# A change to a kernel

A Trainium2 kernel in raw Bass. Each change is traced through the code before it is run; then its result is given, and at the end why.

## The inputs

From the reference program:

~~~python
D_MODEL = 1024
BATCH = 1
SEQ = 512
DEPTH = 1
DEC_BATCH = 8
DEC_SEQ = 8
PAST_LEN = 2048
PAGE_SIZE = 128
HEAD_DIM = 64
D_ATTN = D_MODEL // 2
N_HEADS = D_ATTN // HEAD_DIM
N_KV_HEADS = N_HEADS // 4
GQA_GROUP = N_HEADS // N_KV_HEADS
KV_DIM = N_KV_HEADS * HEAD_DIM
N_BRANCH = 3
CMP_LEN = 32
CMP_STRIDE = 16
CMP_HIDDEN = HEAD_DIM
SEL_BLOCK = 64
N_SEL = 16
WINDOW = 512
ROT_DIM = HEAD_DIM // 4
ROPE_THETA = 500000.0
D_CONV = D_MODEL - D_ATTN
CONV_W = 3
D_MIX = D_ATTN + D_CONV
D_FF = ((8 * D_MODEL + 3 * 256 - 1) // (3 * 256)) * 256
N_IN = D_ATTN + 2 * N_BRANCH * KV_DIM + N_BRANCH * N_HEADS + 3 * D_CONV
Q_BLOCK = 64
EPS = 1e-6
NEG_INF = -1e30
SEL_BONUS = 1e3
kernel_name = 'hymba_nsa_shortconv_adaln_step'
~~~

The reference program's inputs, by name, type and shape:

~~~text
x_prompt: float32 [1, 512, 1024]
x_sample: float32 [8, 8, 1024]
cache_k_cmp: float32 [1, 160, 128, 2, 64]
cache_v_cmp: float32 [1, 160, 128, 2, 64]
cache_k_slc: float32 [1, 160, 128, 2, 64]
cache_v_slc: float32 [1, 160, 128, 2, 64]
state_k_win: float32 [1, 8, 512, 2, 64]
state_v_win: float32 [1, 8, 512, 2, 64]
state_conv: float32 [1, 8, 2, 512]
page_table: int32 [8, 16]
c_prompt: float32 [1, 1024]
c_sample: float32 [8, 1024]
w_ada: float32 [1, 1024, 6144]
b_ada: float32 [1, 6144]
ln1_g: float32 [1, 1024]
w_in: float32 [1, 1024, 2840]
q_norm_g: float32 [1, 64]
k_norm_g: float32 [1, 3, 64]
pe_cmp: float32 [1, 32, 64]
w_ck1: float32 [1, 2048, 64]
w_ck2: float32 [1, 64, 64]
w_cv1: float32 [1, 2048, 64]
w_cv2: float32 [1, 64, 64]
w_conv: float32 [1, 3, 512]
attn_out_g: float32 [1, 512]
conv_out_g: float32 [1, 512]
w_o: float32 [1, 1024, 1024]
ln2_g: float32 [1, 1024]
w_gu: float32 [1, 1024, 5632]
w_down: float32 [1, 2816, 1024]
~~~

## The kernel

This version passes the check below. Parts that the changes do not touch are left out, as marked.

~~~python
from contextlib import ExitStack
import concourse.bass as bass
import numpy as np
from concourse import mybir
ALU = mybir.AluOpType
ACT = mybir.ActivationFunctionType
AX = mybir.AxisListType.X
F32 = mybir.dt.float32
F32R = mybir.dt.float32r
I32 = mybir.dt.int32
U32 = mybir.dt.uint32
D = 1024
SEQ, NB, NQ = 512, 8, 8
TS = NB * NQ
TOK = SEQ + TS
HALF = TOK // 2
# ... lines 17 to 21 left out
PNC = PCH - 1
NF = 2816
NFT = NF // 128
# ... lines 25 to 30 left out
WR = 4
CR = 4
TM = [128, 128, 128, 128, TS]
WIDE = TOK + TS
DN_ORDER = (4, 0, 1, 2, 3)
DN_KC = ((0, 1, 2, 3, 4, 5), (4, 3, 2, 1, 0, 5))
KEPT = NFT + 6
TQ, TKC, TVC, TKS, TVS, TKW, TVW, TG, TEND = 0, 512, 640, 768, 896, 1024, 1152, 1280, 1304
C_ID, C_P8, C_ROPE, C_ROPEC, C_CAUS, C_CMB, C_CM01, C_NEW, C_WIN, C_OVL, C_TRI, C_ONE, C_END = np.cumsum(
    [0, 128, 8, 80, 16, 512, 124, 124, 256, 512, 32, 900, 128]).tolist()
# ... lines 41 to 54 stand in the diff
NST = len(STEPS)
FIRST = [[s for s in range(NST) if STEPS[s][0] == t][0] for t in range(4)] + [NST]
# ... lines 57 to 89 left out
    for gp in range(4):
# ... lines 91 to 101 left out
def plan_banks():
# ... lines 103 to 139 left out
    pairs = len(ring)
# ... lines 141 to 144 left out
    for gp in range(4):
# ... lines 146 to 179 left out
    before = len(ring)
    ring += [("wo", 0, 0), ("wo", 0, 1), ("oT", 4), ("ss", 3)]
    ring += [("wo", 0, t) for t in range(2, 5)]
    for t in range(6):
        if t < 5:
# ... lines 185 to 196 stand in the diff
                        (ring[:pairs], (0, 1, 2, 3, 4, 5)), (ring[pairs:before], (0, 1, 2, 3, 4)),
                        (low_ring, (0, 1, 2, 3, 4)), (extra, (5,)),
                        (ring[before:], (0, 1, 2, 3, 4, 5)), (wide, (6, 7))) + tuple(([k], (b,)) for k, b in last):
# ... lines 200 to 213 left out
def decoder_kernel(nc, a, o):
    at = plan_banks()
    chunks = plan_weights()
    chunk_of = {k: i for i, (k, _) in enumerate(chunks)}
    with ExitStack() as ctx:
        place = {}
        def sb(name, cols, dt=F32, parts=128):
# ... lines 221 to 232 left out
        hT = hbuf[:, :].rearrange("p (k n) -> p k n", k=8)
# ... lines 234 to 242 left out
        wch = wring[:, :].rearrange("p (r k n) -> p r k n", r=WR, k=4)
        arena = sb("arena", NFT * TOK)
        actT = arena[:, :].rearrange("p (i n) -> p i n", i=NFT)
        cring = arena[:, 0:CR * 2048].rearrange("p (r n) -> p r n", r=CR)
        xin = [arena[:, c:c + D] for c in (2048, 3072, 5120, 6144, 7168)]
        xnb = arena[:, 0:2048].rearrange("p (s n) -> p s n", s=2)
# ... lines 249 to 266 left out
        m1s, c11s, m5s = ([uvT[:, HALF * i:HALF * i + HALF] for i in z] for z in ((0, 1), (2, 3), (4, 5)))
# ... lines 268 to 305 left out
        small = sb("small", 256)
# ... lines 307 to 322 left out
        ident = cst[:, C_ID:C_ID + 128]
        ring_hi = [pairs_at(f"ring_hi{q}", mem, 1024 * ((q + 3) % 8), 512)[:, :] for q in range(8)]
# ... lines 325 to 331 stand in the diff
                 ((1, ((hbuf, 0), (hbuf, 4 * HALF))), (2, ((hbuf, 8 * HALF), (hbuf, 12 * HALF))),
# ... lines 333 to 338 stand in the diff
        hhi = pairs_at("hhi", hbuf, 0, 8 * TOK)[:, :].rearrange("p (k n) -> p k n", k=8)
        ws1 = [[pairs_at(f"ws1_{i}_{x}", z, c0, 2048)[:, :] for x, (z, c0) in enumerate(places)]
               for i, places in enumerate((((arena, 4096), (arena, 6144)), ((mem, 4 * TOK + 4096), (arena, 0))))]
# ... lines 342 to 366 left out
        w_loaded = [sem(f"w_loaded{i}") for i in range(WR)]
# ... lines 368 to 373 left out
        x1_out, x1_back, slot_high, slot_low, made, seg_sum, seg_last, seg_high, seg_low, first_silu, second_silu, t_made, c22_made, gu_done = (
            sem(n) for n in ("x1_out", "x1_back", "slot_high", "slot_low", "made", "seg_sum", "seg_last", "seg_high", "seg_low",
                             "first_silu", "second_silu", "t_made", "c22_made", "gu_done"))
# ... lines 377 to 389 stand in the diff
            return bank[at[key][0]]
        def want_free(eng, key):
            b, n = at[key]
            if n:
                eng.wait_ge(bank_free[b], n)
        def want_filled(eng, key):
            b, n = at[key]
            eng.wait_ge(bank_filled[b], n + 1)
        def want_emptied(eng, key):
            b, n = at[key]
            eng.wait_ge(bank_free[b], n + 1)
        def fills(ins, key):
            ins.then_inc(bank_filled[at[key][0]], 1)
        def frees(ins, key):
            ins.then_inc(bank_free[at[key][0]], 1)
# ... lines 405 to 407 left out
        def weights(pe, key):
            i = chunk_of[key]
            pe.wait_ge(w_loaded[i % WR], sum(loads_of(j) for j in range(i % WR, i + 1, WR)))
            return wch[:, i % WR]
        caches = [(("cache_k_cmp", "cache_v_cmp")[u % 2], u // 2, ("xt", u, 3)) for u in range(16)]
        def cache(eng, i, rest=True):
            eng.wait_ge(cache_loaded[slot_of(i)], 16 * (i // CR + 1))
            if i >= 16 and rest:
                eng.wait_ge(cache_rest_loaded[slot_of(i)], 16 * (i // CR - 3))
# ... lines 417 to 423 left out
        def high(copy, dst, src):
            return copy(dst, src)
        def low(eng, dst, src, hi):
            return eng.tensor_tensor(dst, src, hi.bitcast(F32), ALU.subtract)
        def job1_read(eng, j):
# ... lines 429 to 433 left out
            else:
                eng.wait_ge(in_read, n + 1)
# ... lines 436 to 444 left out
        def down_job(j):
            n, i = divmod(j - NFT, 6)
            kc = DN_KC[n][i]
# ... lines 448 to 450 left out
        def reads_job(j):
            if j < NFT:
                return lambda eng: want_filled(eng, ("gu",) + FAST[-1])
            n, i, _, _ = down_job(j)
            return (lambda eng: eng.wait_ge(dn_read, 5 * n + i + 1)) if i < 5 else (
                lambda eng: want_filled(eng, ("dn", n, DN_ORDER[-1])))
        def job_parts(j):
            n, _, kc, nk = down_job(j)
            raw, parts, k0 = wch[:, chunk_of["dn", n, kc] % WR, 0:nk], [], 0
            his, los = dn_w[j % 2]
            for i, lo in enumerate(los):
                m = min(nk - k0, lo.shape[1] // 512)
                if m > 0:
                    hi = his[0][:, 512 * k0:512 * (k0 + m)]
                    parts.append([raw[:, k0:k0 + m]] + [z.rearrange("p (k c) -> p k c", k=m) for z in (hi, lo[:, 0:512 * m])])
                    k0 += m
# ... lines 467 to 473 stand in the diff
            kh, x = {1: (0, 0), 2: (1, 0), 3: (1, 1), 0: (0, 1)}[m]
            return z[:, 4 * kh:4 * kh + 4, x]
# ... lines 476 to 490 stand in the diff
            return slice(c0, c1), rawP[:, 0:4, c0:c1], rawP[:, 4:8, c0:c1], z[:, 0:4], z[:, 4:8]
        def early_cols(t):
            return slice(128 * t, min(128 * t + 128, HALF))
        def job_acts(j):
            _, _, kc, nk = down_job(j)
# ... lines 496 to 515 left out
        def _(sp):
# ... lines 517 to 519 left out
            def load(i):
                if i >= WR:
                    (kind, n, kh), last = chunks[i - WR]
                    if kind == "in":
                        sp.wait_ge(lo1_ready, 2 * n + kh + 1)
                    elif kind == "cv":
# ... lines 526 to 534 stand in the diff
                        want_filled(sp, ("xt", 16 + n, 3))
                    elif kind == "ada":
# ... lines 537 to 543 left out
                dst, k0, nk, w = wch[:, i % WR], 512 * kh, 4, 512
                if kind == "ada":
                    at0 = 0
                    for c0, w in ADA_COLS[n:n + 1] if n < 2 else ADA_COLS[2:]:
                        sp.dma_start(wring[:, 2048 * (i % WR) + at0:2048 * (i % WR) + at0 + w],
                                     a["w_ada"][0, 128 * kh:128 * kh + 128, c0:c0 + w]).then_inc(w_loaded[i % WR], 16)
                        at0 += w
                    return
                if kind == "pc":
                    sp.wait_ge(kvc_stored, 32)
                    sp.dma_start(wring[0:PCH, 2048 * (i % WR):2048 * (i % WR) + 2048],
                                 o[("p_k_cmp", "p_v_cmp")[n]].rearrange("l b (c s) k d -> (l b c) (s k d)", s=16)
                                 ).then_inc(w_loaded[i % WR], 16)
                    return
                if kind == "gu":
                    halves = dst.rearrange("p k n -> p (k n)").rearrange("p (k x c) -> p k x c", k=8, x=2)
                    for x in range(2):
                        c0 = x * NF + 128 * n
                        sp.dma_start(halves[:, :, x], a["w_gu"][0, :, c0:c0 + 128].rearrange("(k p) n -> p k n", p=128)
                                     ).then_inc(w_loaded[i % WR], 16)
                    return
                if kind == "wo" and kh == 0:
                    for k in range(NKV):
                        sp.dma_start(dst[64 * k:64 * k + 64],
                                     a["w_o"][0, 256 * k:256 * k + 256, 512 * n:512 * n + 512].rearrange("(g d) n -> d g n", d=64)
                                     ).then_inc(w_loaded[i % WR], 16)
# ... lines 570 to 575 left out
                if kind == "dn" and kh == 5:
                    nk = NFT - 20
# ... lines 578 to 675 left out
        def _(pool):
# ... lines 677 to 734 left out
            def gates_load(l):
                for y in range(2):
                    at0, cols = (2 * l + y) * 32 * 512, slice(512 * y, 512 * y + 512)
                    pool.dma_start(gbc[:, 0, cols], bass.AP(g_rows.tensor, at0, [[0, 128], [1, 512]])).then_inc(gates_in, 16)
# ... lines 739 to 753 left out
            def sums(s):
                seg, a11, a12, a21, a22 = segment(s)
                for h in range(2):
                    want_emptied(pool, ("hT", SEGS[s][0], h))
                pool.tensor_tensor(s_raw[5][:, :, seg], a21, a22, ALU.add).then_inc(seg_sum, 1)
                pool.tensor_tensor(s_raw[7][:, :, seg], a11, a21, ALU.subtract).then_inc(seg_sum, 1)
# ... lines 760 to 766 stand in the diff
                dst = slot(AT[f, m])[0]
                if m == 5:
                    ins = pool.tensor_tensor(dst, block_of(f, 0), block_of(f, 1), ALU.subtract)
                elif m == 6:
                    pool.wait_ge(made, MADE[f, 5])
                    ins = pool.tensor_tensor(dst, block_of(f, 3), slot(AT[f, 5])[0], ALU.subtract)
                elif m == 7:
                    ins = pool.tensor_tensor(dst, block_of(f, 3), block_of(f, 0), ALU.subtract)
                else:
                    pool.wait_ge(made, MADE[f, 6])
                    ins = pool.tensor_tensor(dst, slot(AT[f, 6])[0], block_of(f, 2), ALU.subtract)
                ins.then_inc(made, 1)
            for t in range(3):
                pool.wait_ge(h_high, t + 1)
# ... lines 781 to 801 stand in the diff
                    gates_load(1)
        def spread_chunks(copy, u, i, n):
# ... lines 804 to 809 left out
        def _(act):
            steps = [0]
            def link(ins):
                steps[0] += 1
                ins.then_inc(act_step, 1)
                act.wait_ge(act_step, steps[0])
# ... lines 816 to 828 left out
            act.activation(scrow, crow, ACT.Silu).then_inc(scrow_ready, 1)
# ... lines 830 to 1035 left out
            for s in range(NST + LAG):
# ... lines 1037 to 1040 left out
                if s < NST:
                    for k in range(NKV):
                        want_emptied(act, ("pS", s, k))
                        for j in range(len(STEPS[s][2])):
                            z, c = probs(s, k, j), column(s, k, j)
                            act.activation(z, z, ACT.Exp, bias=pmin[:, c:c + 1], scale=-1.0, accum_out=psum[:, c:c + 1]).then_inc(p_soft, 1)
# ... lines 1047 to 1065 left out
                if s == SAMPLE_SQUARE:
                    act.wait_ge(attn_ready, 1)
                    link(act.activation(sqo[0:TS, :], pj[0:TS, 4, 0:512], ACT.Square, accum_out=small[0:TS, 4:5]))
                if s == ROOT:
                    want_emptied(act, ("ss", 2))
                    act.activation(ssr[:, 0:384], ssr[:, 0:384], ACT.Sqrt, bias=epst[:, 0:1], scale=1.0 / 512)
                    act.activation(small[0:TS, 12:13], small[0:TS, 4:5], ACT.Sqrt, bias=epst[0:TS, 0:1], scale=1.0 / 512).then_inc(a_root, 1)
# ... lines 1073 to 1075 left out
            def second_half(t):
                want_filled(act, ("hT", t, 1))
                cols = slice(128 * t, 128 * t + 128)
                for k in range(4, 8):
                    ins = act.activation(rawP[:, k, cols], ps(("hT", t, 1))[:, 128 * (k - 4):128 * (k - 3)],
                                         ACT.Identity, bias=mod[:, 1, 1, k, 0:1], scale=mod[:, 1, 0, k, 0:1])
                frees(ins, ("hT", t, 1))
                want_emptied(act, ("hT", t, 1))
                if t < 3:
                    c = early_cols(t)
                    high(act.copy, s_hi[2][:, :, c], rawP[:, 4:8, c]).then_inc(h_high, 1)
                if t > 1:
# ... lines 1088 to 1108 stand in the diff
                n, _, kc, nk = down_job(j)
                weights(act, ("dn", n, kc))
                for raw, hi, lo in job_parts(j):
# ... lines 1112 to 1129 stand in the diff
                    if t >= 2:
                        want_filled(act, ("hT", t - 2, 1))
                    act.activation(xnb[0:TM[t], t % 2, :], xin[t][0:TM[t], :], ACT.Square, accum_out=small[0:TM[t], 16 + t:17 + t]
                                   ).then_inc(x1_square, 1)
# ... lines 1134 to 1173 stand in the diff
                    continue
                if m == 1:
                    first_copy(f)
# ... lines 1177 to 1190 stand in the diff
                want_filled(act, ("dn", n, 4))
                if n:
                    want_emptied(act, ("dn", 0, 4))
                act.copy(dn_tail, ps(("dn", n, 4))[TS:2 * TS, :]).then_inc(dn_tail_ready, 1)
# ... lines 1195 to 1201 left out
        def _(dve):
            steps = [0]
            def link(ins):
                steps[0] += 1
                ins.then_inc(dve_step, 1)
                dve.wait_ge(dve_step, steps[0])
# ... lines 1208 to 1225 left out
            def mod_cols(l):
# ... lines 1227 to 1229 left out
                scale, shift = (mod[:, l, x].rearrange("p (m c) b -> p m c b", m=2) for x in range(2))
# ... lines 1231 to 1286 left out
                    evac(("rows",), colT[:, :], ps(("rows",))[:, 0:52])
# ... lines 1288 to 1717 left out
            def second_norm(t):
                P = TM[t]
# ... lines 1720 to 1725 stand in the diff
            def first_half(t):
                key, cols = ("hT", t, 0), slice(128 * t, 128 * t + 128)
# ... lines 1728 to 1733 left out
                if t < 3:
                    c = early_cols(t)
# ... lines 1736 to 1752 stand in the diff
                for raw, hi, lo in job_parts(j):
                    ins = low(dve, lo, raw, hi)
# ... lines 1755 to 1759 left out
            def first_lows(k0, k1):
                for k in range(k0, k1):
                    dve.wait_ge(first_high, k + 1)
                    low_wide(dve, *job_acts(NFT)[k]).then_inc(first_low, 1)
# ... lines 1764 to 1766 left out
            for n in range(2):
                cols = slice(512 * n, 512 * n + 512)
# ... lines 1769 to 1776 stand in the diff
                        dve.wait_ge(gates_in, 64)
                        if i:
# ... lines 1779 to 1781 left out
                        dve.tensor_tensor(xin[t][0:P, cols], x1t[0:P, :], xin[t][0:P, cols], ALU.add).then_inc(x1_ready, 1)
                    if n and 1 <= t < 5:
                        first_half(t - 1)
                    if n and t in (2, 3):
                        slot_rest(2 * t - 4)
                        slot_rest(2 * t - 3)
            key = ("hT", 4, 0)
            want_filled(dve, key)
            v = rawS.rearrange("p k (b q) -> p k b q", b=8)
# ... lines 1791 to 1824 stand in the diff
                    continue
                if m == 2:
                    first_result(f)
                if m == 6:
                    want_filled(dve, key)
                    want_emptied(dve, ("gu", f, 2))
                    frees(dve.tensor_tensor(m1s[f % 3], ps(key)[:, 0:HALF], m1s[f % 3], ALU.add), key)
# ... lines 1832 to 1839 stand in the diff
                    want_emptied(dve, ("gu", f, 7))
# ... lines 1841 to 1866 stand in the diff
            dve.wait_ge(x1_back, 80)
            def down_out(n, i):
                t, cols = DN_ORDER[i], slice(512 * n, 512 * n + 512)
                key, P = ("dn", n, t), TM[t]
# ... lines 1871 to 1879 left out
                dve.tensor_tensor(xs[0:P, t, cols], yt[0:P, i % 2, :], xs[0:P, t, cols], ALU.add).then_inc(out_ready, 1)
# ... lines 1881 to 1890 left out
        def _(pe):
            def turn(dst, src):
                P = src.shape[0]
                return pe.transpose(dst, src, ident[0:P, 0:P])
            def products(dst, pairs, first, last):
                for k, ((sh, sl), (mh, ml)) in enumerate(pairs):
                    pe.matmul(dst, sh, ml, start=first and k == 0, stop=False)
                    pe.matmul(dst, sl, mh, start=False, stop=False)
                    ins = pe.matmul(dst, sh, mh, start=False, stop=last and k == len(pairs) - 1)
                return ins
# ... lines 1901 to 1933 left out
                fills(turn(ps(("rows",))[:, 0:52], rowb[:, :]), ("rows",))
# ... lines 1935 to 2299 left out
            for s in range(2, NST + LAG + 1):
# ... lines 2301 to 2335 left out
                if s > LAG:
# ... lines 2337 to 2340 left out
                    for j, g in enumerate(gs):
                        for kk in range(t + 1):
                            for k in range(NKV):
                                c0 = (TVS, TVW)[br] + 64 * k
                                last = pe.matmul(ps(("pO", t))[64 * k:64 * k + 64, 128 * g:128 * g + 128], pj[:, kk, c0:c0 + 64],
# ... lines 2346 to 2364 left out
            def project_heads(n, t):
# ... lines 2366 to 2371 left out
                for kk in range(4):
                    last = pe.matmul(ps(key)[0:TM[t], :], oT[:, kk, 128 * t:128 * t + TM[t]], wt[:, kk, :], start=False, stop=kk == 3)
                fills(last, key)
            def turn_sample():
# ... lines 2376 to 2378 left out
                for k in range(4):
                    last = turn(ps(key)[:, TS * k:TS * k + TS], otmp[0:TS, 128 * k:128 * k + 128])
                fills(last, key)
            def turn_normed(t):
                pe.wait_ge(x1n_ready, t + 1)
# ... lines 2384 to 2390 left out
            def turn_last():
                pe.wait_ge(x1n_ready, 5)
                key = ("hT", 4, 0)
                want_free(pe, key)
                for k in range(8):
                    ins = turn(ps(key)[:, TS * k:TS * k + TS], xnb[0:TS, 0, 128 * k:128 * k + 128])
                fills(ins, key)
# ... lines 2398 to 2415 stand in the diff
            sum_squares(3)
            project_heads(0, 0)
# ... lines 2418 to 2421 left out
            for t in range(6):
                if t < 5:
# ... lines 2424 to 2432 stand in the diff
                fast_product(p)
            def down(n, t, j, ks, first, last):
                acts, cols = act_pairs(j), slice(128 * t, 128 * t + 128)
                w = [weight_pairs(j)[k] for k in ks]
                dst = ps(("dn", n, t))[:, :]
# ... lines 2438 to 2440 left out
            for j in range(NFT, NFT + 12):
                n, i, kc, nk = down_job(j)
                if j > NFT:
                    pe.wait_ge(lo_ready, j - NFT)
                if j == NFT:
                    for t in range(5):
                        want_free(pe, ("dn", n, t))
                    for k in range(4):
                        pe.wait_ge(first_low, k + 1)
                        pe.wait_ge(slot_low, NFAST + k + 1)
                        for t in DN_ORDER:
                            ins = down(n, t, j, (k,), k == 0, False)
                    ins.then_inc(dn_read, 1)
                    continue
                for t in DN_ORDER:
# ... lines 2456 to 2462 left out
NORMS = [("kcm", NC, 8, 0, 4, 2, 1), ("kcm", NC, 8, 4, 4, 2, 1)]
# ... lines 2464 to 2497 left out
~~~

## The check

Each version is built for the chip and then run in the instruction-level simulator with its race detector on. The run must end, and the outputs must be finite and agree with the reference within bounds. A version can fail by a data race, a semaphore race, a deadlock, NaN or inf, wrong values, a read of memory that it has not written, or a refusal by the build. The simulator fills memory that was never written with NaN and refuses most reads of bytes that still belong to an earlier tile.

## Change 1, to the kernel above

~~~diff
--- before.py
+++ after.py
@@ -41,14 +41,18 @@
 ADA_AT = {4: 0, 5: 1, 6: 2, 7: 3, 8: 4, 9: 5, 10: 6, 11: 7}
 ADA1_AT = {2: 0, 3: 1, 5: 2, 6: 3, 8: 4, 9: 5, 11: 6, 13: 7}
 X_AT = {8: (0, 1), 9: (2, 3), 10: (4,)}
-FAST = [(f, m) for f in range(3) for m in (1, 2)] + [(f, m) for f in range(3) for m in (5, 6, 7, 4, 3)]
-FAST += [(f, m) for f in range(3, NFT) for m in (1, 2, 5, 6, 7, 4, 3)]
-AT = {x: p for p, x in enumerate(FAST)}
+FAST = [(f, m) for f in range(1, 4) for m in (1, 2)] + [(f, m) for f in range(1, 4) for m in (5, 6, 7, 4, 3)]
+FAST += [(f, m) for f in range(4, NFT) for m in (1, 2, 5, 6, 7, 4, 3)]
 NFAST = len(FAST)
-MADE = {x: i + 1 for i, x in enumerate(x for x in FAST if x[1] in (4, 5, 6, 7))}
+PARTS = [(0, 1), (0, 2), (0, 0), (0, 3)] + FAST
+AT = {x: q for q, x in enumerate(PARTS)}
+NSLOT = len(PARTS)
+MADE = {x: i + 1 for i, x in enumerate([(1, 7)] + [x for x in FAST if x[1] in (4, 5, 6, 7) and x != (1, 7)])}
 SEGS = ((2, 0, 96), (3, 96, 224), (4, 224, 288))
-SEG_HIGH = [(0, 4), (0, 5), (0, 7), (0, 6), (0, 3), (1, 4), (1, 5), (1, 7), (1, 6), (2, 5), (1, 3), (2, 6), (2, 7), (2, 4), (2, 3)]
-SEG_LOW = [(0, 5), (0, 4), (0, 7), (0, 6), (0, 3), (1, 5), (2, 5), (1, 6), (2, 6), (1, 7), (2, 7), (1, 4), (2, 4), (1, 3), (2, 3)]
+SEG_HIGH = [(0, 4), (0, 8), (0, 5), (0, 7), (0, 6), (1, 4), (1, 8), (1, 5), (2, 8), (2, 4), (1, 7), (2, 5), (1, 6), (2, 7), (2, 6),
+            (0, 3), (1, 3), (2, 3)]
+SEG_LOW = [(0, 4), (0, 8), (0, 5), (1, 4), (0, 7), (1, 8), (0, 6), (2, 8), (2, 4), (1, 5), (1, 7), (2, 5), (2, 7), (1, 6), (2, 6),
+           (0, 3), (1, 3), (2, 3)]
 ADA_COLS = [(0, 2048), (3 * D, 2048), (2 * D, 1024), (5 * D, 1024)]
 HEADS_AT_ONCE = (4, 2, 1, 1)
 STEPS = [(t, br, tuple(range(i, i + HEADS_AT_ONCE[t]))) for t in range(4) for br in range(2) for i in range(0, G, HEADS_AT_ONCE[t])]
@@ -185,12 +189,10 @@
             ring.append(("wo", 1, t))
         if 1 <= t < 5:
             ring += [("hT", t - 1, h) for h in range(2)]
-    last = []
-    for p, (f, m) in enumerate(FAST):
-        last.append((("gu", f, m), p % 8))
-        if p == 1:
-            last.append((("hT", 4, 0), 6))
-    last += [(("dn", n, t), b) for n, banks in enumerate(((2, 3, 4, 5, 6), (7, 0, 1, 2, 3))) for t, b in zip(DN_ORDER, banks)]
+    keys = [("gu",) + x for x in FAST]
+    keys = [("gp", 0), ("gp", 1)] + keys[:2] + [("gp", 2), ("gp", 3)] + keys[2:]
+    last = [(("hT", 4, 0), 5)] + [(key, (6, 7, 2, 3, 4, 0, 1, 5)[i % 8]) for i, key in enumerate(keys)]
+    last += [(("dn", n, t), b) for n, banks in enumerate(((5, 6, 7, 2, 3), (4, 0, 1, 5, 6))) for t, b in zip(DN_ORDER, banks)]
     at, used = {}, [0] * 8
     for keys, banks in ((start, (0, 1, 2, 3, 4, 5, 7)), ([("ada", 0)], (6,)), ([("cmp", 15)], (7,)),
                         ([("in", n, t) for n in range(3) for t in range(5)], range(8)),
@@ -325,7 +327,7 @@
         ring_lo = [pairs_at(f"ring_lo{q}", mem, 1024 * ((q + 3) % 8) + 512, 512)[:, :] for q in range(8)]
         ring_raw = [mem[:, 1024 * ((q + 3) % 8) + 512:1024 * ((q + 3) % 8) + 1024] for q in range(8)]
         dn_w = [[[pairs_at(f"dn_w{i}_{y}_{c0}", mem, c0, 512 * n)[:, :] for c0, n in z] for y, z in enumerate(places)]
-                for i, places in enumerate(((((5120, 4),), ((7168, 2), (0, 2))), (((1024, 4),), ((3072, 4),))))]
+                for i, places in enumerate(((((2048, 4),), ((4096, 4),)), (((6144, 4),), ((0, 4),))))]
         c11s.append(arows[:, 4 * HALF:5 * HALF])
         c21 = selb[:, 0:HALF]
         units = {m: [(z, c0) for z, c0 in places] for m, places in
@@ -333,6 +335,7 @@
                   (4, ((cst, C_ROPE), (cst, C_ROPE + 4 * HALF))), (5, ((proj, 0), (proj, 4 * HALF))),
                   (6, ((proj, 8 * HALF), (proj, 12 * HALF))), (3, ((proj, 16 * HALF), (mem, 8192))),
                   (7, ((arows, 0), (proj, 20 * HALF))))}
+        units[8] = units[3]
         s_hi, s_lo = ({m: pairs_at(f"s{y}_{m}", *units[m][y], 4 * HALF)[:, :].rearrange("p (k n) -> p k n", k=4) for m in units}
                       for y in range(2))
         s_raw = {m: units[m][1][0][:, units[m][1][1]:units[m][1][1] + 4 * HALF].rearrange("p (k n) -> p k n", k=4) for m in units}
@@ -377,13 +380,13 @@
         dve_step, act_step = sem("dve_step"), sem("act_step")
         (cleared, scrow_ready, x_square, x_root, xn_ready, hT_ready, u_end_ready, y_ready, y_square, y_inv,
          vT_ready, v_scaled, half_ready, pre_ready, silu_ready, nrm_square, nrm_root, nrm_done, gate_exp, gates_ready,
-         c_exp, c_prob, c_group, sel_ready, s_min, s_exp, o_row, p_in, p_exp, p_prob, p_soft, attn_ready, a_square,
+         c_exp, c_prob, c_group, sel_ready, s_min, s_exp, o_row, p_in, p_exp, p_prob, p_soft, attn_ready, a_square, x1_inv, last_mod,
          a_root, a_ready, o_ready, p_recip, p_scaled, x1_ready, x1_square, x1_root, x1n_ready, dn_read, out_ready, hi_ready, lo_ready,
          h_low, h_high, h_low2, hi1_ready, lo1_ready, in_read, h1_sample, h1_mod,
          h1_hi, halves_ready, first_high, first_low, ada_read, kp_high, kp_low, qp_high, in_tail_ready, dn_tail_ready) = (sem(n) for n in (
             "cleared scrow_ready x_square x_root xn_ready hT_ready u_end_ready y_ready y_square y_inv "
             "vT_ready v_scaled half_ready pre_ready silu_ready nrm_square nrm_root nrm_done gate_exp gates_ready "
-            "c_exp c_prob c_group sel_ready s_min s_exp o_row p_in p_exp p_prob p_soft attn_ready a_square "
+            "c_exp c_prob c_group sel_ready s_min s_exp o_row p_in p_exp p_prob p_soft attn_ready a_square x1_inv last_mod "
             "a_root a_ready o_ready p_recip p_scaled x1_ready x1_square x1_root x1n_ready dn_read out_ready hi_ready lo_ready h_low h_high h_low2 hi1_ready lo1_ready in_read h1_sample h1_mod "
             "h1_hi halves_ready first_high first_low ada_read kp_high kp_low qp_high in_tail_ready dn_tail_ready").split())
         def ps(key):
@@ -467,7 +470,7 @@
             return parts
         def weight_pairs(j):
             if j == NFT:
-                return [(ring_hi[(NFAST + k) % 8], ring_lo[(NFAST + k) % 8]) for k in range(4)]
+                return [(ring_hi[(NSLOT + k) % 8], ring_lo[(NSLOT + k) % 8]) for k in range(4)]
             return [(hi[:, k], lo[:, k]) for raw, hi, lo in job_parts(j) for k in range(raw.shape[1])]
         def block_of(f, m):
             z = wch[:, chunk_of["gu", f, 0] % WR].rearrange("p k n -> p (k n)").rearrange("p (k x c) -> p k x c", k=8, x=2)
@@ -476,15 +479,26 @@
         def slot(q):
             return [z[q % 8].rearrange("p (k c) -> p k c", k=4) for z in (ring_raw, ring_hi, ring_lo)]
         def slot_raw(q):
-            if q >= NFAST:
-                return wch[:, chunk_of["dn", 0, 0] % WR, q - NFAST].rearrange("p (k c) -> p k c", k=4)
-            f, m = FAST[q]
+            if q >= NSLOT:
+                return wch[:, chunk_of["dn", 0, 0] % WR, q - NSLOT].rearrange("p (k c) -> p k c", k=4)
+            f, m = PARTS[q]
             return block_of(f, m) if m < 4 else slot(q)[0]
         def want_slot(eng, q):
-            if q >= 8:
-                want_filled(eng, ("gu",) + FAST[q - 8])
+            if q >= 12:
+                want_filled(eng, ("gu",) + PARTS[q - 8])
+            elif q >= 8:
+                want_filled(eng, ("gp", q // 2 - 2))
             elif q >= 5:
                 want_filled(eng, ("wo", 1, 4))
+        def want_done(eng, f):
+            if f:
+                eng.wait_ge(gu_done, 2 * f)
+            else:
+                want_emptied(eng, ("gp", 1))
+                want_emptied(eng, ("gp", 3))
+        def raw_of(s, m):
+            seg, a11, a12, a21, a22 = segment(s)
+            return {8: a21, 4: a22, 3: a12}[m] if m in (8, 4, 3) else s_raw[m][:, :, seg]
         def segment(s):
             t, c0, c1 = SEGS[s]
             z = rawS[:, :, :] if t == 4 else rawP[:, :, HALF + c0:HALF + c1]
@@ -526,9 +540,10 @@
                         sp.wait_ge(lo1_ready, 6 + 2 * n + 2)
                     elif kind == "gu":
                         sp.wait_ge(slot_low, AT[n, 3] + 1)
-                        sp.wait_ge(made, MADE[n, 4])
+                        if n:
+                            sp.wait_ge(made, MADE[n, 4])
                     elif kind == "dn" and (n, kh) == (0, 0):
-                        sp.wait_ge(slot_low, NFAST + 4)
+                        sp.wait_ge(slot_low, NSLOT + 4)
                     elif kind == "dn":
                         sp.wait_ge(lo_ready, 6 * n + DN_KC[n].index(kh))
                     elif kind == "pc":
@@ -760,7 +775,7 @@
                 pool.wait_ge(seg_sum, 4 * s + 2)
                 pool.tensor_tensor(s_raw[6][:, :, seg], a22, s_raw[7][:, :, seg], ALU.subtract).then_inc(seg_sum, 1)
                 pool.wait_ge(seg_sum, 4 * s + 3)
-                pool.tensor_tensor(s_raw[3][:, :, seg], a12, s_raw[6][:, :, seg], ALU.subtract).then_inc(seg_sum, 1)
+                pool.tensor_tensor(a12, a12, s_raw[6][:, :, seg], ALU.subtract).then_inc(seg_sum, 1)
             def make(f, m):
                 weights(pool, ("gu", f, 0))
                 want_slot(pool, AT[f, m])
@@ -781,21 +796,21 @@
                 c = early_cols(t)
                 low(pool, s_lo[2][:, :, c], rawP[:, 4:8, c], s_hi[2][:, :, c]).then_inc(h_low2, 1)
             sums(0)
-            make(0, 5)
-            make(0, 6)
             sums(1)
+            for m in (7, 5, 6):
+                make(1, m)
             for p, (f, m) in enumerate(FAST):
                 if m == 6:
                     want_emptied(pool, ("gu", f, 5))
                     want_emptied(pool, ("gu", f, 6))
-                    if f:
-                        pool.wait_ge(gu_done, 2 * f)
+                    if f > 1:
+                        pool.wait_ge(gu_done, 2 * f - 2)
                     pool.tensor_tensor(t_sum, m1s[f % 3], m5s[f % 2], ALU.add).then_inc(t_made, 1)
                 if m == 7:
                     want_emptied(pool, ("gu", f, 7))
-                    pool.wait_ge(t_made, f + 1)
+                    pool.wait_ge(t_made, f)
                     pool.tensor_tensor(m5s[f % 2], u3, m5s[f % 2], ALU.add).then_inc(c22_made, 1)
-                if p + 8 < NFAST and FAST[p + 8][1] >= 4:
+                if 0 < p < NFAST - 8 and FAST[p + 8][1] >= 4:
                     make(*FAST[p + 8])
                 if p == 24:
                     pool.wait_ge(x1_ready, 10)
@@ -1088,21 +1103,28 @@
                     seg, _, _, _, a22 = segment(t - 2)
                     high(act.copy, s_hi[4][:, :, seg], a22).then_inc(seg_high, 1)
             def sums_high(s, m):
-                seg, _, _, _, a22 = segment(s)
-                if s < 2:
+                seg = segment(s)[0]
+                if m in (4, 8):
+                    if s == 2:
+                        act.wait_ge(last_mod, 1)
+                    else:
+                        want_emptied(act, ("hT", SEGS[s][0], 0))
+                elif s < 2:
                     act.wait_ge(seg_sum, 4 * s + 1 + (5, 7, 6, 3).index(m))
                 else:
-                    act.wait_ge(seg_last, {5: 1, 7: 2, 6: 3, 3: 4, 4: 1}[m])
-                high(act.copy, s_hi[m][:, :, seg], a22 if m == 4 else s_raw[m][:, :, seg]).then_inc(seg_high, 1)
+                    act.wait_ge(seg_last, 1 + (5, 7, 6, 3).index(m))
+                if m == 3:
+                    want_filled(act, ("gp", 3))
+                high(act.copy, s_hi[m][:, :, seg], raw_of(s, m)).then_inc(seg_high, 1)
             def slot_cast(q):
-                if q >= NFAST:
+                if q >= NSLOT:
                     weights(act, ("dn", 0, 0))
                     want_slot(act, q)
-                elif FAST[q][1] < 4:
-                    weights(act, ("gu", FAST[q][0], 0))
+                elif PARTS[q][1] < 4:
+                    weights(act, ("gu", PARTS[q][0], 0))
                     want_slot(act, q)
                 else:
-                    act.wait_ge(made, MADE[FAST[q]])
+                    act.wait_ge(made, MADE[PARTS[q]])
                 high(act.copy, slot(q)[1], slot_raw(q)).then_inc(slot_high, 1)
             def high_job(j):
                 reads_job(j - 2)(act)
@@ -1112,18 +1134,20 @@
                     ins = high(act.copy, hi, raw)
                 ins.then_inc(hi_ready, 1)
                 if j != KEPT:
-                    act.wait_ge(gu_done, 2 * (4 * kc + nk))
+                    want_done(act, 4 * kc + nk - 1)
                     for raw, hi, lo in job_acts(j):
                         ins = high(act.copy, hi[:, :, 0:TOK], raw)
                     ins.then_inc(hi_ready, 1)
             def first_acts(k0, k1):
                 want_filled(act, ("gu", NFT - 1, 2))
                 for k in range(k0, k1):
-                    act.wait_ge(gu_done, 2 * k + 2)
+                    want_done(act, k)
                     raw, hi, _ = job_acts(NFT)[k]
                     high(act.copy, hi[:, :, 0:TOK], raw).then_inc(first_high, 1)
-            for t in range(6):
-                if t < 5:
+            for t in range(5):
+                if t == 4:
+                    second_half(3)
+                if True:
                     act.wait_ge(x1_ready, 5 + t + 1)
                     if t:
                         act.wait_ge(x1_square, t)
@@ -1134,40 +1158,52 @@
                     act.wait_ge(x1_square, t + 1)
                     act.activation(small[0:TM[t], 24 + t:25 + t], small[0:TM[t], 16 + t:17 + t], ACT.Sqrt,
                                    bias=epst[0:TM[t], 0:1], scale=1.0 / D).then_inc(x1_root, 1)
-                if 1 <= t < 5:
-                    if t == 4:
-                        sums_high(0, 3)
+                if 1 <= t < 4:
                     second_half(t - 1)
                 if t in (1, 2):
                     slot_cast(2 * t - 2)
                     slot_cast(2 * t - 1)
                 if t == 3:
+                    sums_high(0, 8)
+                    slot_cast(4)
                     for m in (5, 7, 6):
                         sums_high(0, m)
+            act.wait_ge(x1_inv, 1)
+            act.activation(xnb[0:TS, 0, :], xin[4][0:TS, :], ACT.Copy, scale=small[0:TS, 28:29]).then_inc(x1n_ready, 1)
             def first_copy(f):
                 key = ("gu", f, 1)
                 want_filled(act, key)
                 if f >= 3:
-                    act.wait_ge(gu_done, 2 * (f - 3) + 2)
+                    want_done(act, f - 3)
                 frees(act.copy(m1s[f % 3], ps(key)[:, 0:HALF]), key)
+            def plain_silu(i, dst):
+                want_filled(act, ("gp", i))
+                frees(act.activation(dst, ps(("gp", i))[:, 0:HALF], ACT.Silu), ("gp", i))
+            slot_cast(5)
+            sums_high(1, 8)
+            plain_silu(0, c11s[0])
             sums_high(1, 5)
-            first_copy(0)
-            slot_cast(4)
+            sums_high(2, 8)
+            sums_high(2, 4)
+            slot_cast(6)
             sums_high(1, 7)
-            slot_cast(5)
+            first_copy(1)
+            sums_high(2, 5)
             sums_high(1, 6)
-            sums_high(2, 5)
-            slot_cast(6)
-            sums_high(1, 3)
-            first_copy(1)
-            sums_high(2, 6)
             slot_cast(7)
             sums_high(2, 7)
-            sums_high(2, 4)
+            sums_high(2, 6)
+            plain_silu(2, c21)
             slot_cast(8)
-            sums_high(2, 3)
+            slot_cast(9)
             first_copy(2)
-            slot_cast(9)
+            slot_cast(10)
+            slot_cast(11)
+            for s in range(3):
+                sums_high(s, 3)
+            first_copy(3)
+            slot_cast(12)
+            slot_cast(13)
             for p, (f, m) in enumerate(FAST):
                 key = ("gu", f, m)
                 if p < 6:
@@ -1177,14 +1213,14 @@
                 if m == 5:
                     want_filled(act, key)
                     if f >= 2:
-                        act.wait_ge(gu_done, 2 * (f - 2) + 2)
+                        want_done(act, f - 2)
                     frees(act.copy(m5s[f % 2], ps(key)[:, 0:HALF]), key)
                     want_emptied(act, ("gu", f, 2))
                     act.activation(c11s[f % 3], c11s[f % 3], ACT.Silu).then_inc(first_silu, 1)
                 if m == 3:
                     want_emptied(act, ("gu", f, 4))
                     act.activation(c21, c21, ACT.Silu).then_inc(second_silu, 1)
-                slot_cast(p + 4)
+                slot_cast(p + 8)
                 if NFAST - 5 <= p < NFAST - 1:
                     first_acts(p - NFAST + 5, p - NFAST + 6)
             def down_tail(n):
@@ -1720,6 +1756,9 @@
                 dve.wait_ge(x1_root, t + 1)
                 if t >= 2:
                     want_filled(dve, ("hT", t - 2, 1))
+                if t == 4:
+                    dve.reciprocal(small[0:P, 24 + t:25 + t], small[0:P, 24 + t:25 + t]).then_inc(x1_inv, 1)
+                    return
                 link(dve.reciprocal(small[0:P, 24 + t:25 + t], small[0:P, 24 + t:25 + t]))
                 dve.tensor_scalar(xnb[0:P, t % 2, :], xin[t][0:P, :], small[0:P, 24 + t:25 + t], None, ALU.mult
                                   ).then_inc(x1n_ready, 1)
@@ -1736,17 +1775,17 @@
                     link(high(dve.tensor_copy, s_hi[1][:, :, c], rawP[:, 0:4, c]))
                     low(dve, s_lo[1][:, :, c], rawP[:, 0:4, c], s_hi[1][:, :, c]).then_inc(h_low, 1)
             def sums_low(s, m):
-                seg, _, _, _, a22 = segment(s)
+                seg = segment(s)[0]
                 if m in (7, 6):
                     dve.wait_ge(seg_last if s == 2 else seg_sum, (0 if s == 2 else 4 * s) + {7: 3, 6: 4}[m])
                 dve.wait_ge(seg_high, SEG_HIGH.index((s, m)) + 1)
-                low(dve, s_lo[m][:, :, seg], a22 if m == 4 else s_raw[m][:, :, seg], s_hi[m][:, :, seg]).then_inc(seg_low, 1)
+                low(dve, s_lo[m][:, :, seg], raw_of(s, m), s_hi[m][:, :, seg]).then_inc(seg_low, 1)
             def slot_rest(q):
                 dve.wait_ge(slot_high, q + 1)
-                if q < NFAST and FAST[q][1] == 5:
-                    dve.wait_ge(made, MADE[FAST[q][0], 6])
-                if q < NFAST and FAST[q][1] == 6:
-                    dve.wait_ge(made, MADE[FAST[q][0], 4])
+                if q < NSLOT and PARTS[q][1] == 5:
+                    dve.wait_ge(made, MADE[PARTS[q][0], 6])
+                if q < NSLOT and PARTS[q][1] == 6:
+                    dve.wait_ge(made, MADE[PARTS[q][0], 4])
                 low(dve, slot(q)[2], slot_raw(q), slot(q)[1]).then_inc(slot_low, 1)
             def low_job(j):
                 dve.wait_ge(hi_ready, weights_high(j))
@@ -1769,8 +1808,11 @@
                 for t in range(6):
                     if n and t:
                         second_norm(t - 1)
-                        for m in {4: (5, 4), 5: (7, 6, 3)}.get(t, ()):
-                            sums_low(0, m)
+                        if t == 4:
+                            sums_low(0, 4)
+                            sums_low(0, 8)
+                            slot_rest(4)
+                            sums_low(0, 5)
                     if t < 5:
                         key, i, P = ("wo", n, t), 5 * n + t, TM[t]
                         want_filled(dve, key)
@@ -1791,34 +1833,48 @@
             A, B = (mod[:, 1, x, :, 1:9].unsqueeze(3).to_broadcast([128, 8, 8, 8]) for x in range(2))
             frees(dve.tensor_tensor(v, ps(key)[:, :].rearrange("p (k b q) -> p k b q", k=8, b=8), A, ALU.mult), key)
             want_emptied(dve, key)
-            link(dve.tensor_tensor(v, v, B, ALU.add))
-            slot_rest(4)
+            dve.tensor_tensor(v, v, B, ALU.add).then_inc(last_mod, 1)
+            dve.wait_ge(last_mod, 1)
             seg, a11, a12, a21, a22 = segment(2)
             dve.tensor_tensor(s_raw[5][:, :, seg], a21, a22, ALU.add).then_inc(seg_last, 1)
-            slot_rest(5)
+            sums_low(2, 8)
+            sums_low(2, 4)
+            def plain_product(i, gated, dst):
+                want_emptied(dve, ("gp", i - 1))
+                want_filled(dve, ("gp", i))
+                frees(dve.tensor_tensor(dst, gated, ps(("gp", i))[:, 0:HALF], ALU.mult), ("gp", i))
+            plain_product(1, c11s[0], actT[:, 0, 0:HALF])
+            slot_rest(6)
+            dve.tensor_tensor(s_raw[7][:, :, seg], a11, a21, ALU.subtract).then_inc(seg_last, 1)
             sums_low(1, 5)
-            dve.tensor_tensor(s_raw[7][:, :, seg], a11, a21, ALU.subtract).then_inc(seg_last, 1)
             dve.wait_ge(seg_last, 2)
             dve.tensor_tensor(s_raw[6][:, :, seg], a22, s_raw[7][:, :, seg], ALU.subtract).then_inc(seg_last, 1)
+            sums_low(1, 7)
             dve.wait_ge(seg_last, 3)
-            dve.tensor_tensor(s_raw[3][:, :, seg], a12, s_raw[6][:, :, seg], ALU.subtract).then_inc(seg_last, 1)
+            dve.tensor_tensor(a12, a12, s_raw[6][:, :, seg], ALU.subtract).then_inc(seg_last, 1)
+            slot_rest(7)
             sums_low(2, 5)
-            slot_rest(6)
             def first_result(f):
                 key = ("gu", f, 2)
                 want_filled(dve, key)
                 want_emptied(dve, ("gu", f, 1))
                 if f >= 3:
-                    dve.wait_ge(gu_done, 2 * (f - 3) + 2)
+                    want_done(dve, f - 3)
                 frees(dve.tensor_tensor(c11s[f % 3], ps(key)[:, 0:HALF], m1s[f % 3], ALU.add), key)
+            first_result(1)
+            sums_low(2, 7)
             sums_low(1, 6)
             sums_low(2, 6)
-            slot_rest(7)
-            first_result(0)
-            for m, q in ((7, 8), (4, 9)):
-                sums_low(1, m)
-                sums_low(2, m)
-                slot_rest(q)
+            slot_rest(8)
+            plain_product(3, c21, actT[:, 0, HALF:TOK])
+            slot_rest(9)
+            first_result(2)
+            slot_rest(10)
+            slot_rest(11)
+            for s in range(3):
+                sums_low(s, 3)
+            slot_rest(12)
+            slot_rest(13)
             for p, (f, m) in enumerate(FAST):
                 key = ("gu", f, m)
                 if p < 7:
@@ -1832,8 +1888,8 @@
                 if m == 7:
                     want_filled(dve, key)
                     want_emptied(dve, ("gu", f, 6))
-                    if f:
-                        dve.wait_ge(gu_done, 2 * f)
+                    if f > 1:
+                        dve.wait_ge(gu_done, 2 * f - 2)
                     frees(dve.tensor_tensor(u3, ps(key)[:, 0:HALF], m1s[f % 3], ALU.add), key)
                 if m == 4:
                     want_filled(dve, key)
@@ -1841,26 +1897,23 @@
                     frees(dve.tensor_tensor(c21, u3, ps(key)[:, 0:HALF], ALU.subtract), key)
                 if m == 3:
                     want_filled(dve, key)
-                    dve.wait_ge(t_made, f + 1)
+                    dve.wait_ge(t_made, f)
                     frees(dve.tensor_tensor(t_sum, ps(key)[:, 0:HALF], t_sum, ALU.add), key)
-                if p == 7:
-                    sums_low(1, 3)
-                    sums_low(2, 3)
-                slot_rest(p + 3)
-                if p in (8, 10):
-                    first_result(p // 2 - 3)
+                slot_rest(p + 7)
+                if p == 8:
+                    first_result(3)
                 if m == 3:
                     want_emptied(dve, key)
-                    dve.wait_ge(first_silu, f + 1)
+                    dve.wait_ge(first_silu, f)
                     if f == 3:
                         dve.wait_ge(x1_out, 80)
                     dve.tensor_tensor(actT[:, f, 0:HALF], c11s[f % 3], t_sum, ALU.mult).then_inc(gu_done, 1)
-                    dve.wait_ge(second_silu, f + 1)
-                    dve.wait_ge(c22_made, f + 1)
+                    dve.wait_ge(second_silu, f)
+                    dve.wait_ge(c22_made, f)
                     dve.tensor_tensor(actT[:, f, HALF:TOK], c21, m5s[f % 2], ALU.mult).then_inc(gu_done, 1)
                 if NFAST - 4 <= p:
                     first_lows(p - NFAST + 4, p - NFAST + 5)
-            slot_rest(NFAST + 3)
+            slot_rest(NSLOT + 3)
             for j in range(NFT + 1, NFT + 7):
                 low_job(j)
             dve.wait_ge(gates_in, 128)
@@ -2398,18 +2451,27 @@
             def fast_product(p):
                 f, m = FAST[p]
                 key = ("gu", f, m)
-                if f == 0:
-                    if m == 1:
-                        pe.wait_ge(h_low, 3)
-                    elif m == 2:
-                        pe.wait_ge(h_low2, 3)
-                    else:
-                        pe.wait_ge(seg_low, SEG_LOW.index((2, m)) + 1)
-                pe.wait_ge(slot_low, p + 1)
+                if f == 1 and m > 2:
+                    pe.wait_ge(seg_low, SEG_LOW.index((2, m)) + 1)
+                pe.wait_ge(slot_low, AT[f, m] + 1)
                 want_free(pe, key)
-                _, hi, lo = slot(p)
+                _, hi, lo = slot(AT[f, m])
                 fills(products(ps(key)[:, 0:HALF], [((hi[:, k], lo[:, k]), (s_hi[m][:, k], s_lo[m][:, k])) for k in range(4)],
                                True, True), key)
+            def plain_step(i):
+                key, (rows, cols) = ("gp", i), divmod(i, 2)
+                if i == 0:
+                    pe.wait_ge(h_low, 3)
+                    pe.wait_ge(h_low2, 3)
+                if i == 2:
+                    pe.wait_ge(seg_low, SEG_LOW.index((2, 4)) + 1)
+                pe.wait_ge(slot_low, 2 * cols + 2)
+                want_free(pe, key)
+                pairs = []
+                for m, q in zip(((1, 2), (8, 4))[rows], (2 * cols, 2 * cols + 1)):
+                    _, hi, lo = slot(q)
+                    pairs += [((hi[:, k], lo[:, k]), (s_hi[m][:, k], s_lo[m][:, k])) for k in range(4)]
+                fills(products(ps(key)[:, 0:HALF], pairs, True, True), key)
             project_conv(0, 0)
             project_conv(0, 1)
             turn_sample()
@@ -2424,9 +2486,13 @@
                     project_conv(1, t)
                     project_heads(1, t)
                 else:
+                    plain_step(0)
+                    plain_step(1)
+                    turn_last()
                     fast_product(0)
                     fast_product(1)
-                    turn_last()
+                    plain_step(2)
+                    plain_step(3)
                 if 1 <= t < 5:
                     turn_normed(t - 1)
             for p in range(2, NFAST):
~~~

### Trace

1. Hunks in order.
- Tables: FAST now starts at f=1; PARTS, NSLOT, AT, MADE, SEG_HIGH and SEG_LOW are rebuilt.
- Banks: `gp` keys are added, and gu, hT4 and dn are dealt to banks anew.
- dn_w addresses move; `units[8] = units[3]`; semaphores x1_inv and last_mod are added.
- Helpers: weight_pairs and slot_raw use NSLOT; want_slot, want_done and raw_of are new or changed.
- SP: gu and dn load waits change.
- Pool: sums writes a12 in place; the make order and the gu_done and t_made counts change.
- ACT: sums_high, slot_cast, the sample norm, plain_silu and a new cast order.
- DVE: second_norm(4) returns early; sums_low, slot_rest, plain_product and a new order of lows.
- PE: fast_product waits by AT; plain_step is added.

2. Table sizes. FAST has 6 + 15 + 18*7 = 147 entries, so NSLOT = 151. AT: (0,1),(0,2),(0,0),(0,3) are 0..3, (1,1)=4, (1,2)=5, (2,1)=6, (2,2)=7, (3,1)=8, (3,2)=9, (1,5)=10, (1,6)=11, (1,7)=12, (1,4)=13. MADE: (1,7)=1, (1,5)=2, (1,6)=3, (1,4)=4.

3. Does Pool make in MADE order? It runs `for m in (7, 5, 6): make(1, m)`. At p=0, FAST[8]=(1,7) is skipped by `0 < p`, and at p=1, FAST[9]=(1,4) is made. Counts 1, 2, 3, 4 match. make(1,7) waits for gu(1,1) to be filled, which of the slots needs only 0..4 from DVE. No cycle there.

4. Is a12 overwritten while still needed? Columns 0:224 are written by Pool after its own s_lo[2] lows, with seg_sum waits between. Columns 224:288 are written by DVE after plain_product(1), whose fill follows PE's `pe.wait_ge(h_low2, 3)`. Both orders hold.

5. Do units 8 and 3 clash? ACT's sums_high with m=3 does `want_filled(act, ("gp", 3))`, and DVE's low follows through seg_high. PE's reads of unit 8 finish with gp 3, so the reuse is covered.

6. Algebra of the plain steps. Slots 0,1 hold the two gate blocks and slots 2,3 the two up blocks. Steps 0 and 1 use operands 1,2; steps 2 and 3 use 8,4. silu(gp0)*gp1 and silu(gp2)*gp3 land in the halves of actT[:,0]. Correct in form.

7. ACT order against SEG_HIGH. second_half(2) gives (0,4). At t=3 come (0,8),(0,5),(0,7),(0,6). second_half(3) gives (1,4). Then (1,8),(1,5),(2,8),(2,4),(1,7),(2,5),(1,6),(2,7),(2,6), and the three m=3 casts. All 18 match. ACT slot casts run 0..13 without a gap: 0..3 at t=1,2, 4 at t=3, 5 after the norm, then 6..13.

8. Does the DVE order match SEG_LOW? In the n loop at t=4: `sums_low(0, 4)`, `sums_low(0, 8)`, `slot_rest(4)`, `sums_low(0, 5)`. The old dictionary entry for t=5, `(7, 6, 3)`, is gone and nothing is printed for t=5. After the loop come (2,8),(2,4), plain_product(1), slot_rest(6), (1,5),(1,7), slot_rest(7), (2,5), first_result(1), (2,7),(1,6),(2,6), slot_rest(8), plain_product(3), slot_rest(9), first_result(2), slots 10, 11, then (0,3),(1,3),(2,3), slots 12, 13.
   SEG_LOW also lists (1,4),(0,7),(1,8),(0,6). No call makes them, and slot_rest(5) is absent too.

9. Could they stand in an omitted line? Hunk `-1769,8 +1808,11` is complete with 3+5+3 new lines. The next hunk, `-1791,34 +1833,48`, adds up to 48 lines and its offset agrees. Lines 1782 to 1790 are printed and unchanged; 1779 to 1781 are unchanged old code inside the x1 section. The old code after the loop issued slot_rest(4) and (5) itself, so no unchanged line supplies slot 5. The calls are missing.

10. Run the counts. slot_low is 5 after slots 0..4. fast_product(0) needs 5. fast_product(1) needs AT+1 = 6, which slot_rest(6) supplies, so PE reads ring_lo[5] without its low half computed. That damages values but does not stop.
    plain_step(2) needs SEG_LOW.index((2,4))+1 = 9. seg_low goes 3, then (2,8)=4, (2,4)=5, (1,5)=6, (1,7)=7, (2,5)=8. DVE's first_result(1) needs gu(1,2), already possible, then (2,7)=9. PE goes on, reading s_lo[8] and s_lo[4] with segment 1 not computed.

11. Further: (1,6)=10, (2,6)=11. slot_rest(8) needs slot_cast(8), which needs gp 2: filled. slot_low is 8 after slot 8 and 9 after slot 9; gu(2,2) needs 8, gu(3,1) needs 9, gu(3,2) needs 10, given by slot 10. slot_rest(11) needs made 4, and Pool's make(1,4) needs gu(1,2): filled. Then (0,3)=12, (1,3)=13, (2,3)=14.
    PE at (1,5) needs index 11 + 1 = 12: it passes. PE at (1,6) executes `pe.wait_ge(seg_low, SEG_LOW.index((2, m)) + 1)`. The index of (2,6) is 14, so the wait is for 15. The printed calls total 18 - 4 = 14. No call in the later DVE loop raises seg_low, as the old `p == 7` lows were removed. PE waits for ever, and DVE then waits for gu(1,6).

12. Does a race come before that? The hi halves of slot 5 and of unit 8 are still ordered: slot_rest(6) waits slot_high 7 and later lows wait later seg_high values. Missing writers create no unordered pair. Old contents of mem at the unwritten lows might be stale or unwritten; the writers of that part are left out.

13. Remaining place: PE's down step keeps `pe.wait_ge(slot_low, NFAST + k + 1)`, while the slot read is NSLOT + k. For k=0 that waits for 148 where 152 would be the matching count. first_low 1 is raised at DVE's p = 143, before slot_rest(151) at p = 144. That is a possible data race, but it lies far past the stop.

14. Weighing. The seg_low shortfall, 14 against 15, holds on every schedule and is met in f=1. The stale lows of slot 5 and segment 1 come earlier, yet would show only as values or, if never written, as NaN. The late race at the down step cannot be reached. The forecast is a hang with PE stuck at product (1,6).

Verdict before the run: it deadlocks (chance of passing: 3 in 100).

### Result

The version read memory that it had not written, or went out of bounds.

~~~text
RuntimeError: Attempt to read data for sbuf tensor ring_lo5_62 (id: 46) accessed memory that's potentially conflicting with
  - mem (line 224, 
~~~

## Trying a fix

Steps 8 to 10 found it: `ring_lo5_62` in the message, cut after `mem (line 224,`, is the low half of slot 5, whose `slot_rest(5)` is missing. The repair supplies all five absent calls in `SEG_LOW` order, and step 13's late wait gets `NSLOT`.

~~~diff
--- before.py
+++ after.py
@@ -1814,4 +1814,10 @@
                             slot_rest(4)
                             sums_low(0, 5)
+                        if t == 5:
+                            sums_low(1, 4)
+                            sums_low(0, 7)
+                            slot_rest(5)
+                            sums_low(1, 8)
+                            sums_low(0, 6)
                     if t < 5:
                         key, i, P = ("wo", n, t), 5 * n + t, TM[t]
@@ -2514,5 +2520,5 @@
                     for k in range(4):
                         pe.wait_ge(first_low, k + 1)
-                        pe.wait_ge(slot_low, NFAST + k + 1)
+                        pe.wait_ge(slot_low, NSLOT + k + 1)
                         for t in DN_ORDER:
                             ins = down(n, t, j, (k,), k == 0, False)
~~~

Slot lows now run 0 to 154 in order, and the 18 segment lows match `SEG_LOW`, so product (1,2) finds slot 5 written and the wait for 15 is met. The new calls follow `second_norm(4)`, which lets ACT reach `slot_cast(5)` and `sums_high(1, 8)`, so no cycle is seen. The last wait, 155, equals the total raised. A hidden overlap in left-out lines, such as the earlier writes to unit 8, is the remaining risk; passing is likely. Chance of passing: 82 in 100.

The patched version passed the check.

The patched version passed, so the five calls and the `NSLOT` wait together remove the stop; it was not run on a chip. The patch cures the fault and keeps the change's plan. No run tested the down step's wait alone, so that hunk rests on the code. The calls could also stand right after the loop, before `key = ("hT", 4, 0)`.

## Why change 1 failed

The rule comes from the check, which refuses most reads that break it: a tile's bytes must be written under its name before they are read. `slot_low` is a bare count, so a wait on it names a slot only while DVE calls `slot_rest` for every slot in order. Before the change `slot_rest(4)` and `slot_rest(5)` both stood after the loop, and the count matched. With slot 5 left out, `pe.wait_ge(slot_low, AT[f, m] + 1)` passes for block (1,2) on slot 6's increment.

By the code a chip would be harmed too: the product takes stale low parts, and PE later waits for `seg_low` 15 of 14 (not run).

The trace in hindsight. Step 10 found the fault itself, "PE reads ring_lo[5] without its low half computed", then added "That damages values but does not stop". That was assumed. The stated check refuses most reads of unwritten bytes or of another tile's, and `pairs_at(f"ring_lo{q}", mem, ...)` shows a separately named tensor over `mem`.

Step 12 then left open whether the bytes were stale or unwritten and pointed to omitted writers. Printed code makes the second likely for this name: the one printed write to a ring_lo tile is `low(dve, slot(q)[2], ...)` in `slot_rest`, and slots 0 to 4 use tiles 0 to 4. Step 14 repeated the assumption of step 10 in "would show only as values or, if never written, as NaN", and ranked the hang first although this read comes earlier on PE's in-order queue.

Steps 8 and 11 hold: 14 calls against a wait for 15, a real but later stop. Step 13 holds too: the count 148 is short of 152 for slot 151, and the patched version has `NSLOT + k + 1`.

To carry over. When a change reorders work behind a counting semaphore, match each wait's count to the exact item written. If an item is skipped, class the first read of its never-written tile that the check refuses (it refuses most) as the failure before any later deadlock.
